# A change to a kernel

A Trainium2 kernel in raw Bass. Each change is traced through the code before it is run; then its result is given, and at the end why.

## The inputs

From the reference program:

~~~python
D_MODEL = 1024
BATCH = 1
SEQ = 128
DEPTH = 2
DEC_BATCH = 1
DEC_SEQ = 512
PAST_LEN = 128
GRID_W = 64
N_EVEN = (DEPTH + 1) // 2
N_ODD = DEPTH // 2
NA_HEADS = 8
NA_HEAD_DIM = 64
NA_ROWS = 8
NA_COLS = 16
MLA_HEADS = 8
MLA_Q_RANK = 384
MLA_KV_RANK = 256
MLA_NOPE_DIM = 64
MLA_ROPE_DIM = 32
MLA_V_DIM = 64
RET_HEADS = 4
RET_DK = D_MODEL // RET_HEADS
RET_DV = 2 * D_MODEL // RET_HEADS
RET_CHUNK = 128
FFN_DIM = ((8 * D_MODEL // 3 + 127) // 128) * 128
N_MOD = 9
Q_BLOCK = 128
ROPE_BASE = 10000.0
EPS = 1e-6
NA_WIDTH = NA_HEADS * NA_HEAD_DIM
MLA_OUT = MLA_HEADS * MLA_V_DIM
EVEN_IN = 3 * NA_WIDTH + MLA_Q_RANK + MLA_KV_RANK + MLA_ROPE_DIM
RET_IN = 2 * RET_HEADS * RET_DK + 3 * RET_HEADS * RET_DV
kernel_name = 'hybrid_diffusion_na_mla_retention_step'
_drawn_inputs = setup_inputs
def setup_inputs(seed: int = 0) -> dict:
    key = jax.random.key(seed)
    ks = iter(jax.random.split(key, 32))
    f32 = jnp.float32
    D = D_MODEL
    def nrm(shape, scale):
        return jax.random.normal(next(ks), shape, f32) * scale
    base_decay = jnp.log(1.0 - 2.0 ** (-5.0 - jnp.arange(RET_HEADS, dtype=f32)))
    return {
        'x_prompt': nrm((BATCH, SEQ, D), 1.0),
        'x_sample': nrm((DEC_BATCH, DEC_SEQ, D), 1.0),
        'c': nrm((DEC_BATCH, D), 1.0),
        'cache_na_k': nrm((DEC_BATCH, N_EVEN, PAST_LEN, NA_HEADS, NA_HEAD_DIM), 1.0),
        'cache_na_v': nrm((DEC_BATCH, N_EVEN, PAST_LEN, NA_HEADS, NA_HEAD_DIM), 1.0),
        'cache_mla_ckv': nrm((DEC_BATCH, N_EVEN, PAST_LEN, MLA_KV_RANK), 1.0),
        'cache_mla_krope': nrm((DEC_BATCH, N_EVEN, PAST_LEN, MLA_ROPE_DIM), 1.0),
        'state_ret': nrm((DEC_BATCH, N_ODD, 2, RET_HEADS, RET_DK, RET_DV), 0.5),
        'c_ctx': nrm((D,), 1.0),
        'norm_g': 1.0 + nrm((DEPTH, 3, D), 0.05),
        'ada_w': nrm((DEPTH, D, N_MOD * D), 0.5 * D ** -0.5),
        'ada_b': nrm((DEPTH, N_MOD * D), 0.02),
        'ffn_w13': nrm((DEPTH, 2, D, 2 * FFN_DIM), D ** -0.5),
        'ffn_w2': nrm((DEPTH, 2, FFN_DIM, D), FFN_DIM ** -0.5),
        'mix_w_in': nrm((N_EVEN, D, EVEN_IN), D ** -0.5),
        'mla_q_norm': 1.0 + nrm((N_EVEN, MLA_Q_RANK), 0.05),
        'mla_kv_norm': 1.0 + nrm((N_EVEN, MLA_KV_RANK), 0.05),
        'mla_w_uq': nrm((N_EVEN, MLA_Q_RANK, MLA_HEADS * (MLA_NOPE_DIM + MLA_ROPE_DIM)), MLA_Q_RANK ** -0.5),
        'mla_w_ukv': nrm((N_EVEN, MLA_KV_RANK, MLA_HEADS * (MLA_NOPE_DIM + MLA_V_DIM)), MLA_KV_RANK ** -0.5),
        'na_rpb': nrm((N_EVEN, NA_HEADS, 2 * NA_ROWS - 1, 2 * NA_COLS - 1), 0.05),
        'mix_w_out': nrm((N_EVEN, NA_WIDTH + MLA_OUT, D), (NA_WIDTH + MLA_OUT) ** -0.5),
        'ret_w_in': nrm((N_ODD, D, RET_IN), D ** -0.5),
        'ret_log_decay': base_decay[None, None, :] * (1.0 + nrm((N_ODD, 2, RET_HEADS), 0.1)),
        'ret_w_out': nrm((N_ODD, RET_HEADS * RET_DV, D), (RET_HEADS * RET_DV) ** -0.5),
        'final_norm_g': 1.0 + nrm((D,), 0.05),
    }
def setup_inputs(seed=0):
    import zlib
    import numpy as np
    out = dict(_drawn_inputs(seed))
    spreads = {}
    factors = {'cache_na_k': 3.336,
     'cache_mla_ckv': 6.46,
     'cache_mla_krope': 8.0,
     'mla_q_norm': 8.0,
     'na_rpb': 64.0}
    for name, (base, spread) in spreads.items():
        noise = np.random.default_rng([zlib.crc32(name.encode()), seed]).standard_normal(out[name].shape)
        drawn = base * np.exp(spread * noise) if base else spread * noise
        out[name] = __import__('jax').numpy.asarray(drawn.astype(out[name].dtype))
    for name, factor in factors.items():
        out[name] = (out[name] * factor).astype(out[name].dtype)
    return out
~~~

## The kernel

This version passes the check below. Parts that the changes do not touch are left out, as marked.

~~~python
import math
from contextlib import ExitStack
import numpy as np
import concourse.bass as bass
from concourse import mybir
D = 1024
P = 128
KD = D // P
NCTX, NLAT, PAST = 128, 512, 128
T = NCTX + NLAT
HT = T // 2
NT = T // P
# ... lines 13 to 16 left out
RH, DK, DV = 4, 256, 512
F = 2816
FT = F // P
ROUNDS = (6, 6, 6, 4)
LAST = len(ROUNDS) - 1
NMOD = 9
EPS = 1e-6
RING = 4
LEAD = 2
BW = 1024
F0 = [sum(ROUNDS[:r]) for r in range(len(ROUNDS))]
PER = [BW // (nf * P) for nf in ROUNDS]
RB = [2 * F0[r] + sum(KD // per for per in PER[:r]) for r in range(len(ROUNDS))]
FFN_BLOCKS = 2 * FT + sum(KD // per for per in PER)
CLASSIC = (4, 2, 2, 2)
T_PAIR = (1, 0, 0, 0)
EM_BLOCKS = 31
# ... lines 34 to 41 left out
ADA_FFN = [sum(ADA_UP[q]) + ADA_GATE[q] + sum(ADA_DN[q]) for q in range(4)]
# ... lines 43 to 45 left out
FFN_AT = [0, FFN_BLOCKS + EM_BLOCKS, 2 * FFN_BLOCKS + EM_BLOCKS,
          3 * FFN_BLOCKS + EM_BLOCKS + RH * RET_HEAD_BLOCKS]
EM_AT = FFN_BLOCKS
RET_AT = 3 * FFN_BLOCKS + EM_BLOCKS
# ... lines 50 to 56 stand in the diff
NA_WINDOW = {1: (0, 192), 2: (64, 256), 3: (192, 256), 4: (320, 192)}
NA_CHUNKS = {1: [(0, 0), (64, 6), (192, 4)], 2: [(0, 1), (128, 2), (256, 4)],
# ... lines 59 to 66 left out
class Head:
    def __init__(self, hd):
        self.qk = RET_AT + (16 + RET_HEAD_BLOCKS * (hd - 1) if hd else 0)
# ... lines 70 to 86 stand in the diff
    return 0 if k == 0 else 1 + (k - 1) % 2
def summed(nn, k, h=0):
    return SQ_ADDS[nn] + (k if k < MH[nn] else k + h * (KD - MH[nn]))
# ... lines 90 to 94 left out
FFN_X = [0, 48, 80, 144]
EM_X, RET_X = 32, 112
def pair_block(q, r, u):
    return FFN_AT[q] + RB[r] + 2 * u
def down_block(q, r, m):
    return FFN_AT[q] + RB[r] + 2 * ROUNDS[r] + m // PER[r]
# ... lines 101 to 106 left out
def seventh(q, f):
    return sum(FT - c for c in CLASSIC[:q]) + f - CLASSIC[q]
def weight_slots(q, shift):
    last_use = {}
    for n in range(FFN_AT[q] - RING, FFN_AT[q]):
        for half in range(2):
            last_use[2 * ((n + shift) % RING) + half] = (n, ("block", n))
    slot, after = {}, {}
    at, turn = 2 * ((FFN_AT[q] + shift) % RING), FFN_AT[NFFN] + 1
# ... lines 116 to 137 left out
    for hd in range(RH):
# ... lines 139 to 160 left out
def build(nc, a):
# ... lines 162 to 164 left out
    with ctx:
# ... lines 166 to 313 left out
        wt_load = [sem(f"wt_load{i}") for i in range(RING)]
        wt_hi, wt_lo = sem("wt_hi"), sem("wt_lo")
        wt_free = sem("wt_free")
# ... lines 317 to 331 left out
        x_h0, dn_half = sem("x_h0"), sem("dn_half")
        n_var, n_pow, n_diag, n_rb = sem("n_var"), sem("n_pow"), sem("n_diag"), sem("n_rb")
# ... lines 334 to 357 left out
        r_rope, r_ev, r_kt, r_ktev = sem("r_rope"), sem("r_ev"), sem("r_kt"), sem("r_ktev")
# ... lines 359 to 367 left out
        SLOTS, AFTER, SHIFT = [], [], [0]
        for q in range(NFFN):
            slot, after, shift = weight_slots(q, SHIFT[-1])
# ... lines 371 to 380 left out
        def done(n):
            return n + RING + 1
        def raw_of(kind, n):
            return raw[:, PLACE[(kind, n)] % RING, :]
        def loaded(engine, kind, n):
            at = PLACE[(kind, n)]
            engine.wait_ge(wt_load[at % RING], 16 * (at // RING + 1))
# ... lines 388 to 401 left out
        def wait_slot(engine, q, key):
            kind, *user = AFTER[q][key]
            if kind == "block":
                engine.wait_ge(wt_free, done(user[0]))
            elif user[1] < 5:
                engine.wait_ge(left_free, 5 * user[0] + user[1] + 1)
            else:
                engine.wait_ge(wt_free, done(user[2] + user[1] - 5))
# ... lines 410 to 445 left out
        def _(sp):
# ... lines 447 to 455 left out
            for i, (kind, n) in enumerate(ORDER):
# ... lines 457 to 463 left out
                if kind == "w":
                    cols = block_cols(n)
                    sp.dma_start(raw[:, i % RING, 0:cols], a["ws"][n][:, 0:cols]).then_inc(wt_load[i % RING], 16)
                else:
                    sp.dma_start(raw[:, i % RING, :], a["ada"][2 * KD + n]).then_inc(wt_load[i % RING], 16)
# ... lines 469 to 474 left out
            sp.wait_ge(r_sxout, 16 * 2 * RH)
        @block.gpsimd
        def _(pool):
            def add_square(nn, k, h):
                pool.wait_ge(sq_done, squared(nn, k, h or 0))
                if summed(nn, k, h or 0) > 1:
                    pool.wait_ge(sq_add, summed(nn, k, h or 0) - 1)
                acc_sq, new_sq = ((tmp_q[:, i, :] if h is None else half_of(tmp_q[:, i, :], h))
                                  for i in (0, sq_slot(k)))
                pool.tensor_tensor(acc_sq, acc_sq, new_sq, ALU.add).then_inc(sq_add, 1)
# ... lines 485 to 488 left out
            def norm_pow(nn):
                if nn:
                    for k in range(1, MH[nn]):
                        add_square(nn, k, None)
                    for k in range(MH[nn], KD):
# ... lines 494 to 503 stand in the diff
                    add_square(nn, KD - 1, 1)
                    if low:
# ... lines 506 to 511 stand in the diff
                pool.wait_ge(h_hi, chunk(nn, h, k))
# ... lines 513 to 534 left out
            pool.wait_ge(wt_free, done(pair_block(0, LAST, ROUNDS[LAST] - 1) + 1))
# ... lines 536 to 579 left out
            for hd in range(RH):
# ... lines 581 to 584 left out
                for i, (t, s, reads, makes) in enumerate(STEPS):
                    g = NSTEP * hd + i
                    if reads:
                        def q_decay(j, tt, ss):
                            if j == 0:
                                pool.wait_ge(r_tab, 4 * hd + 4)
                                pool.wait_ge(r_rope, 4 * hd + 4)
# ... lines 592 to 627 left out
        def _(act):
            def split(n, slot=None):
                if n >= NBLOCKS:
                    return
                loaded(act, "w", n)
                act.wait_ge(wt_free, n + 1)
                act.activation(w2[:, slot_of(n), 0, :], raw_of("w", n), ACT.Copy).then_inc(wt_hi, 1)
# ... lines 635 to 654 left out
            def norm_sq(k, nn, ready, h=None):
                if not nn:
                    act.wait_ge(x_ld[k // 2], 16)
                elif h == 0:
                    act.wait_ge(x_h0, X_H0[nn] + k - MH[nn] + 1)
                else:
                    act.wait_ge(x_upd, ready + k + 1)
                if k >= 3:
                    act.wait_ge(sq_add, summed(nn, k - 2, h or 0))
                elif nn:
# ... lines 665 to 669 left out
            def after_chunk(nn, h, k, ready):
                if nn and h == 0 and k == 2:
# ... lines 672 to 683 stand in the diff
                        if nn in NORM_BEFORE:
                            for c0, c1, st in half_parts(h):
                                ins = act.activation(h_value(h, k)[:, c0 - h * HT:c1 - h * HT], tmp_u[:, k % 4, c0:c1],
                                                     ACT.Identity, bias=mod[:, NMOD * l + 3 * s, k, st:st + 1])
                            ins.then_inc(h_val, 1)
                            act.wait_ge(h_val, 16 * NORM_BEFORE.index(nn) + 8 * h + k + 1)
                            act.activation(half_of(h2[:, k, 0, :], h), h_value(h, k), ACT.Copy).then_inc(h_hi, 1)
                            after_chunk(nn, h, k, ready)
                            continue
                        odd = k % 2
                        for c0, c1, st in half_parts(h):
                            ins = act.activation(tmp_u[:, k % 4, c0:c1] if odd else h2[:, k, 0, c0:c1],
                                                 tmp_u[:, k % 4, c0:c1], ACT.Identity,
                                                 bias=mod[:, NMOD * l + 3 * s, k, st:st + 1])
                        if odd:
                            ins.then_inc(h_sum, 1)
                            act.wait_ge(h_sum, 8 * (nn == 4) + 4 * h + k // 2 + 1)
                            ins = act.activation(half_of(h2[:, k, 0, :], h), half_of(tmp_u[:, k % 4, :], h), ACT.Copy)
                        ins.then_inc(h_hi, 1)
# ... lines 703 to 710 stand in the diff
            def first_result(sg, s):
                act.wait_ge(left_free, 5 * sg + 1)
# ... lines 713 to 718 left out
            def first_pairs(q, r, u):
# ... lines 720 to 726 left out
                elif seven:
# ... lines 728 to 733 left out
                act.wait_ge(wt_free, done(n + 1))
# ... lines 735 to 754 left out
            def seven_products(q, r, u):
# ... lines 756 to 784 left out
                act.wait_ge(wt_free, done(n))
# ... lines 786 to 793 left out
            def ffn(q):
                nn, n0, xb = NORM_AFTER[q], down_block(q, LAST, 0), FFN_X[q] + 8 * LAST
# ... lines 796 to 810 left out
                        for m in range(7):
                            left_high(q, f, n, m)
# ... lines 813 to 826 stand in the diff
            act.activation(sc.rearrange("p k s -> p (k s)"), cc, ACT.Silu).then_inc(sc_done, 1)
            for b in range(4, ADA1, 2):
                act.dma_start(ada1[b // 2], a["ada"][b:b + 2].rearrange("b p c -> p b c")
                              ).then_inc(ada1_load[b // 2], 16)
            for k in range(MH[0]):
                norm_sq(k, 0, 0)
            for h in range(2):
                for k in range(MH[0], KD):
                    norm_sq(k, 0, 0, h)
            for j in range(2):
                act.wait_ge(ada_op, 16 * (j + 1))
                act.activation(acc[0:2, j, :], bank2(j)[0:2, :], ACT.Copy).then_inc(ada_rowc, 1)
                if j == 0:
# ... lines 840 to 846 stand in the diff
            act.wait_ge(h_lo, 16)
# ... lines 848 to 851 left out
            for e in range(13):
                if e:
                    split(n0 + e + LEAD, (n0 + e + LEAD) % RING)
                act.wait_ge(wt_free, done(n0 + e))
                src = pair(EM_PAIR[e])
# ... lines 857 to 873 left out
            for j in range(5):
                split(n0 + 13 + j + LEAD, (n0 + 13 + j + LEAD) % RING)
            act.wait_ge(wt_free, done(n0 + 13))
# ... lines 877 to 921 left out
            def o_part(p, base):
                act.wait_ge(pv_mm, 10 * (base + p) + 10)
                if p == 0:
                    act.wait_ge(wt_free, done(n0 + 21))
# ... lines 926 to 929 left out
            for t in range(len(V_AT)):
                if t < len(V_AT) - 1:
                    act.wait_ge(v_mm, t + 1)
                else:
                    act.wait_ge(wt_free, done(n0 + 17))
# ... lines 935 to 962 left out
            split(n0 + 22 + LEAD, (n0 + 22 + LEAD) % RING)
            for t in range(6):
                if t < 5:
                    act.wait_ge(vb_mm, t + 1)
                else:
                    act.wait_ge(wt_free, done(n0 + 22))
                act.activation(va[:, t, :], ps[:, 2 + t, :], ACT.Copy).then_inc(vb_ev, 1)
            for p in range(4):
                n = n0 + 23 + p
                split(n + LEAD, (n + LEAD) % RING)
# ... lines 973 to 976 left out
                act.wait_ge(wt_free, done(n))
# ... lines 978 to 987 left out
            pt_evac(2 * NU - 1)
# ... lines 989 to 1001 stand in the diff
            act.wait_ge(st_mm, 10)
# ... lines 1003 to 1007 left out
            def lead(n):
                split(n + LEAD, (n + LEAD) % RING)
            def begin(hd):
                if hd:
                    lead(HEADS[hd].qk)
                lead(HEADS[hd].qk + 1)
# ... lines 1014 to 1018 left out
                for s in range(2):
                    c = s * RH + hd
                    act.activation(rtab[:, s, :], rcon[:, s, :], ACT.Exp, scale=lgn[:, c:c + 1]).then_inc(r_tab, 1)
                for s in range(2):
                    c = s * RH + hd
# ... lines 1024 to 1026 left out
                lead(HEADS[hd].qk + 2)
                lead(HEADS[hd].qk + 3)
            begin(0)
            for hd in range(RH):
                H = HEADS[hd]
                for u in range(4):
                    lead(H.v + u)
                act.wait_ge(wt_free, done(H.v + 3))
                for t in range(NT):
                    act.activation(rv[:, t, :], ps[:, H.banks[t], :], ACT.Copy).then_inc(r_ev, 1)
                act.wait_ge(r_tab, 4 * hd + 4)
                for s in range(2):
                    for u in range(4):
                        lead((H.gb if s else H.gf) + u)
                        for t in RET_KT[u] if s == 0 else ():
                            act.wait_ge(r_kt, NT * hd + t + 1)
                            for d in range(2):
                                ins = act.activation(rkt[:, d, t, :], ps[:, 5 + t % 3, 0:DK], ACT.Copy,
                                                     scale=kdec[:, d * RH + hd:d * RH + hd + 1])
                            ins.then_inc(r_ktev, 1)
                    act.wait_ge(wt_free, done((H.gb if s else H.gf) + 3))
                    for t in range(NT):
                        act.activation(rg[:, s, t, :], ps[:, (5 + t) % 8 if s else H.banks[t], :], ACT.Silu
# ... lines 1050 to 1060 left out
                if hd + 1 < RH:
                    begin(hd + 1)
                act.wait_ge(r_yc, hd + 1)
                act.activation(g2[:, 0:4, 0, 0:NCTX], ps[:, 0, :].rearrange("p (j t) -> p j t", j=4), ACT.Copy)
                for j in range(4):
# ... lines 1066 to 1078 stand in the diff
        @block.vector
        def _(dve):
# ... lines 1081 to 1085 left out
            def split(n):
                if n < NBLOCKS:
                    dve.wait_ge(wt_hi, n + 1)
                    slot, cols = slot_of(n), block_cols(n)
                    dve.tensor_tensor(w2[:, slot, 1, 0:cols], raw_of("w", n)[:, 0:cols],
                                      w2[:, slot, 0, 0:cols].bitcast(fp32), ALU.subtract).then_inc(wt_lo, 1)
# ... lines 1092 to 1126 left out
            def half_diag(nn, h):
                dve.wait_ge(n_pow, 2 * nn + h + 1)
                dve.tensor_tensor(hdiag[0:ST], ident[0:ST, 0:ST].rearrange("p (o c) -> p o c", o=1)
                                  .to_broadcast([ST, NS, ST]),
                                  nrs[0:ST, NS * h:NS * h + NS].rearrange("p (t o) -> p t o", o=1)
                                  .to_broadcast([ST, NS, ST]), ALU.mult).then_inc(n_diag, 1)
# ... lines 1133 to 1137 left out
            def half_lines(nn, h, l, s, after):
                xn = x_cols if nn < 2 else x
                dve.wait_ge(n_rb, 2 * nn + h + 1)
                for k in range(KD + 2):
                    if k < KD:
                        if k >= 4 and nn in NORM_BEFORE:
                            dve.wait_ge(h_val, 16 * NORM_BEFORE.index(nn) + 8 * h + k - 3)
                        elif k >= 4:
                            low_done(dve, nn, h, k - 4)
                        for c0, c1, st in half_parts(h):
                            ins = dve.scalar_tensor_tensor(tmp_u[:, k % 4, c0:c1], xn[:, k, c0:c1], amul[:, k, st:st + 1],
                                                           pair(2)[:, c0:c1], ALU.mult, ALU.mult)
                        ins.then_inc(n_u, 1)
                    if k >= 2 and k % 2 == 0:
                        dve.wait_ge(h_hi, chunk(nn, h, k - 2))
                        if nn in NORM_BEFORE:
                            ins = dve.tensor_tensor(half_of(h2[:, k - 2, 1, :], h), h_value(h, k - 2),
                                                    half_of(h2[:, k - 2, 0, :], h).bitcast(fp32), ALU.subtract)
                        for c0, c1, st in half_parts(h) if nn not in NORM_BEFORE else ():
                            ins = dve.scalar_tensor_tensor(h2[:, k - 2, 1, c0:c1], tmp_u[:, (k - 2) % 4, c0:c1],
                                                           mod[:, NMOD * l + 3 * s, k - 2, st:st + 1],
                                                           h2[:, k - 2, 0, c0:c1].bitcast(fp32), ALU.add, ALU.subtract)
                        ins.then_inc(h_lo, 1)
                    if k in after:
                        after[k]()
            def half_out(h, after):
                dve.wait_ge(n_rb, 12 + h + 1)
                for k in range(KD):
# ... lines 1166 to 1168 left out
                    if k in after:
                        after[k]()
            def add_half(m, h, pr, g, count):
                xn = x_cols if count <= EM_X else x
                if count > 8:
                    dve.wait_ge(x_upd, count - 8)
                for c0, c1, st in half_parts(h):
# ... lines 1176 to 1191 stand in the diff
                    dve.wait_ge(x_upd, count - 8)
                for part, st in ((ctx_of, 0), (lat_of, 1)):
# ... lines 1194 to 1310 left out
            def seven_products(q, r, u):
# ... lines 1312 to 1318 left out
                def first_half_out(f, n, s):
                    dve.wait_ge(wt_free, done(n + 1))
# ... lines 1321 to 1383 left out
            def ffn(q, l, s):
                nn, n0, xb = NORM_AFTER[q], down_block(q, LAST, 0), FFN_X[q] + 8 * LAST
                for r, nf in enumerate(ROUNDS):
# ... lines 1387 to 1398 left out
                    for m in range(KD):
                        d = down_block(q, r, m)
                        dve.wait_ge(wt_free, done(d))
# ... lines 1402 to 1404 left out
                        elif nxt[1] < CLASSIC[q]:
                            if m < 6:
                                split(nxt[2] + m - 4)
                        elif m == 4:
                            left_low(*nxt, 0)
                            left_first_sum(*nxt)
                        elif m == 5:
# ... lines 1412 to 1415 left out
                        elif m == 6:
# ... lines 1417 to 1422 left out
                        ada_blocks(int(m < ADA_DN[q][r]))
# ... lines 1424 to 1430 stand in the diff
                            dve.wait_ge(wt_free, done(n0 + j))
                            add_to_x(m, m % 3, gate, xb + m + 1)
                            ada_blocks(int(m < ADA_DN[q][LAST]))
                        else:
                            dve.wait_ge(dn_half, DN[nn] + m - MH[nn] + 1)
                            add_half(m, 0, m % 3, gate, xb + m + 1)
                def add1(m):
                    if m % 2:
                        dve.wait_ge(wt_free, done(n0 + m // 2))
# ... lines 1440 to 1446 stand in the diff
            NORM_LS = [(0, 1), (1, 0), (1, 1)]
            def last_projection(nn, n0, out_at, g, xb, l, s):
# ... lines 1449 to 1455 stand in the diff
                            add_to_x(m, (m + 1) % 3, g, xb + m + 1)
                        else:
                            dve.wait_ge(dn_half, DN[nn] + m - MH[nn] + 1)
                            add_half(m, 0, (m + 1) % 3, g, xb + m + 1)
                def add1(m):
                    if m % 2:
                        dve.wait_ge(wt_free, done(out_at + m // 2))
# ... lines 1463 to 1469 stand in the diff
            for k in range(1, MH[0]):
# ... lines 1471 to 1474 left out
            for h in range(2):
                for k in range(MH[0], KD):
# ... lines 1477 to 1492 left out
            half_lines(0, 0, 0, 0, {1: shift_out})
            half_lines(0, 1, 0, 0, {3: lambda: split(2)})
# ... lines 1495 to 1520 left out
            dve.wait_ge(wt_free, done(n0 + 13))
# ... lines 1522 to 1596 left out
            for j in range(4):
                split(n0 + 18 + j + LEAD)
                dve.wait_ge(wt_free, done(n0 + 18 + j))
# ... lines 1600 to 1635 left out
            def rotate(dst, e, scaled, count, pr):
# ... lines 1637 to 1652 left out
                dve.tensor_tensor(lat_of(dst), lat_of(dst), rtmp, ALU.add
                                  ).then_inc(r_rope, 1)
                dve.wait_ge(r_rope, count)
            def query_key(hd, e):
# ... lines 1657 to 1659 left out
                dve.wait_ge(wt_free, done(n))
# ... lines 1661 to 1665 left out
            for hd in range(RH):
                H = HEADS[hd]
# ... lines 1668 to 1734 left out
                for j in range(4):
                    n = H.out + j
                    split(n + LEAD)
                    dve.wait_ge(wt_free, done(n))
# ... lines 1739 to 1742 left out
        def _(pe):
            def have(n, i=None):
                pe.wait_ge(wt_lo, n + 1 if i is None else i * RING + (n + 1))
            def ch_tile(n, pr, rhs, cols=P, kts=KD, base=0, width=HT, start_wait=None, free=True):
                slot = slot_of(n)
                for k in range(kts):
                    if start_wait:
                        start_wait(k)
                    for wi, ri in ((0, 0), (0, 1), (1, 0)):
                        for half in range(2):
                            at = base + k * cols
                            mm = pe.matmul(pair_half(pr, half, width),
                                           w2[:, slot, wi, at:at + cols], rhs(k, ri)[:, half * width:(half + 1) * width],
                                           start=(k == 0 and wi == 0 and ri == 0),
                                           stop=(k == kts - 1 and wi == 1))
                if free:
                    mm.then_inc(wt_free, 1)
                return mm
            def ch_tiles(ns, prs, h_wait):
                for k in range(KD):
                    h_wait(k)
                    for n, pr in zip(ns, prs):
# ... lines 1765 to 1770 left out
                        if k == KD - 1:
                            mm.then_inc(wt_free, 1)
            def of_h(k, ri):
# ... lines 1774 to 1788 left out
            def half_rb(nn, h):
                pe.wait_ge(n_diag, 2 * nn + h + 1)
                pe.matmul(pair_half(2, h), ones[0:ST, :], hdiag[0:ST].rearrange("p t c -> p (t c)"),
                          start=True, stop=True).then_inc(n_rb, 1)
            def halves(ns, prs, nn):
                for h in range(2):
# ... lines 1795 to 1801 stand in the diff
                            for wi, ri in ((0, 0), (0, 1), (1, 0)):
                                mm = pe.matmul(pair_half(pr, h), w2[:, slot_of(n), wi, k * P:(k + 1) * P],
                                               half_of(h2[:, k, ri, :], h), start=(k == 0 and wi == 0 and ri == 0),
                                               stop=(k == KD - 1 and wi == 1))
                            if h and k == KD - 1:
                                mm.then_inc(wt_free, 1)
# ... lines 1808 to 1820 left out
            def seven_products(q, r, u):
                f, n, s = F0[r] + u, pair_block(q, r, u), u % 2
                sg, first = seventh(q, f), f == CLASSIC[q]
                def multiply(m, bank, rhs, start):
                    if m < 5:
                        pe.wait_ge(left_lo, 5 * sg + m + 1)
                    else:
                        have(n + m - 5)
# ... lines 1829 to 1835 left out
                    mm.then_inc(left_free if m < 5 else wt_free, 1)
# ... lines 1837 to 1864 left out
            def first_two(q, r):
                nf = ROUNDS[r]
                pe.wait_ge(up_free, FT * q + F0[r] + nf + 1)
                for m in range(2):
                    have(down_block(q, r, m))
                    down_part(q, r, m, m, 0, nf - 1)
            def ffn(q, nn):
                for r, nf in enumerate(ROUNDS):
                    for u in range(nf):
# ... lines 1874 to 1881 left out
                        if f == 0:
                            halves((n, n + 1), (0, 1), nn)
# ... lines 1884 to 1888 left out
                    for m in range(KD):
                        have(down_block(q, r, m))
                        if m >= 4:
                            pe.wait_ge(x_upd, FFN_X[q] + 8 * r + m - 3)
                        down_part(q, r, m, m % 4, nf - 1 if m < 2 else 0, nf).then_inc(wt_free, 1)
                nn, n0, xb, nf = NORM_AFTER[q], down_block(q, LAST, 0), FFN_X[q] + 8 * LAST, ROUNDS[LAST]
                for m in range(MH[nn]):
                    have(n0 + m // 2)
                    if m >= 3:
                        pe.wait_ge(x_upd, xb + m - 2)
                    mm = down_part(q, LAST, m, m % 3, nf - 1 if m < 2 else 0, nf)
                    if m % 2:
                        mm.then_inc(wt_free, 1)
                for h in range(2):
# ... lines 1903 to 1917 stand in the diff
                if q == 3:
                    half_sum(6, 1)
                    half_rb(6, 1)
            NORM_AFTER = [1, 3, 4, 6]
# ... lines 1922 to 1945 left out
            half_rb(0, 1)
# ... lines 1947 to 1955 stand in the diff
                ch_tile(n0 + e, EM_PAIR[e], of_h)
                j = e - 6
# ... lines 1958 to 1966 left out
            def tok_tiles(n_first, blocks, src, ktot, tiles, bank_of, wait_of, ones_tile=tok_tile, after=None,
                          tile_done=None):
                for u in range(blocks):
                    n = n_first + u
                    have(n)
# ... lines 1972 to 1982 left out
                    mm.then_inc(wt_free, 1)
# ... lines 1984 to 2069 left out
            tok_tiles(n0 + 14, 4, of_h, KD, range(len(V_AT)), lambda t: V_BANK[t], v_wait,
# ... lines 2071 to 2073 left out
            def out_proj(n, xb, lag, lo, pairs=None, before_last_pair=None):
                for j in range(4):
                    have(n + j)
                    for v in range(2):
                        m = 2 * j + v
                        if m >= lag:
                            pe.wait_ge(x_upd, xb + m - lag + 1)
                        if m == 3 and before_last_pair is not None:
                            before_last_pair()
                        pr = pairs[m % lag] if pairs is not None else (m + 1) % lag
                        mm = ch_tile(n + j, pr, of_g, kts=4, base=v * 4 * P, free=False, start_wait=(
                            lambda k: pe.wait_ge(o_lo, lo + k + 1)) if m == 0 else None)
                    mm.then_inc(wt_free, 1)
            def last_out_proj(n, xb, lo, nn):
                for m in range(MH[nn]):
                    j, v = divmod(m, 2)
                    have(n + j)
                    if m >= 3:
                        pe.wait_ge(x_upd, xb + m - 2)
                    mm = ch_tile(n + j, (m + 1) % 3, of_g, kts=4, base=v * 4 * P, free=False, start_wait=(
                        lambda k: pe.wait_ge(o_lo, lo + k + 1)) if m == 0 else None)
                    if v:
                        mm.then_inc(wt_free, 1)
                for h in range(2):
                    for m in range(MH[nn], KD):
# ... lines 2099 to 2113 stand in the diff
            out_proj(n0 + 18, EM_X, 4, 0)
            def ckv_tile(ap, t):
# ... lines 2116 to 2118 left out
            tok_tiles(n0 + 22, 1, lambda k, ri: ckv2[:, k, ri, :], 2, range(6), lambda t: 2 + t,
                      lambda t: pe.wait_ge(x_upd, EM_X + 5 + t // 2), ckv_tile, None, vb_mm)
            pe.wait_ge(c_lo, 5)
            for p in range(4):
                n = n0 + 23 + p
                have(n)
                for c in range(3 * p, 3 * p + 3):
                    if c == 0:
                        pe.wait_ge(x_upd, EM_X + 8)
                    elif c < 4:
# ... lines 2129 to 2136 left out
                    if c % 3 < 2:
                        ch_tile(n, c % 4, lambda k, ri: cq2[:, k, ri, :], kts=3, base=c % 3 * 3 * P, free=False
                                ).then_inc(mp_mm, 1)
                    else:
                        ch_tile(n, c % 4, lambda k, ri: ckv2[:, k, ri, :], kts=2, base=6 * P, width=(PAST + T) // 2)
# ... lines 2142 to 2145 left out
                        score_mm(NU, False)
            attend(NU, 2 * NU, False)
# ... lines 2148 to 2163 stand in the diff
                def transposed_keys(t):
                    pe.wait_ge(r_rope, 4 * hd + 4)
# ... lines 2166 to 2180 left out
                def between(u):
                    for t in RET_KT[u]:
                        transposed_keys(t)
                    for t in RET_AT_TILES[u]:
                        chunk_scores(t)
                tok_tiles(H.gf, 4, of_h, KD, range(NT), lambda t: H.banks[t],
                          lambda t: pe.wait_ge(r_ev, 15 * hd + t + 1), after=between)
                def gb_wait(t):
                    if t < 3:
                        pe.wait_ge(r_atev, NT * (hd + 1))
                    else:
                        pe.wait_ge(r_ev, 15 * hd + 5 + H.banks.index((5 + t) % 8) + 1)
                tok_tiles(H.gb, 4, of_h, KD, range(NT), lambda t: (5 + t) % 8, gb_wait)
# ... lines 2194 to 2227 left out
                def next_query_key(e):
# ... lines 2229 to 2231 left out
                    if e == 3:
                        pe.wait_ge(r_rope, 4 * (hd + 1) + 3)
                    ch_tile(HEADS[hd + 1].qk + e, HEADS[hd + 1].pairs[e], of_h)
                last = hd == RH - 1
                if not last:
                    for e in range(3):
                        next_query_key(e)
                    pe.wait_ge(r_rope, 4 * (hd + 1) + 2)
# ... lines 2240 to 2248 left out
                if not last:
                    next_query_key(3)
                    out_proj(H.out, RET_X + 8 * hd, 4, 8 + 4 * hd, RET_PAIRS,
                             lambda: pe.wait_ge(r_rope, 4 * (hd + 1) + 4))
# ... lines 2253 to 2422 left out
~~~

## The check

Each version is built for the chip and then run in the instruction-level simulator with its race detector on. The run must end, and the outputs must be finite and agree with the reference within bounds. A version can fail by a data race, a semaphore race, a deadlock, NaN or inf, wrong values, a read of memory that it has not written, or a refusal by the build. The simulator fills memory that was never written with NaN and refuses most reads of bytes that still belong to an earlier tile. The race detector takes semaphore waits and drains, with what follows from them, as order. Queue order serves between TensorE's matmuls and transposes, except in the row-tile case below; on another engine it does not order a compute instruction's write after an earlier compute instruction's read, whatever the distance. It also counts as data races, when nothing orders them, two engines on one PSUM bank and 32-partition quadrant, reads included; two matmuls from different row tiles of one tiling mode into one bank and quadrant; and two Pool instructions in which different Q7 cores both read or both write the same 16 partitions, the cores being counted from each operand's start partition. A wait on an engine's compute instruction covers its earlier compute instructions. Most reads of SBUF or PSUM bytes last written under another tensor's name are refused, padding included.

## Change 1, to the kernel above

~~~diff
--- before.py
+++ after.py
@@ -50,7 +50,7 @@
 NBLOCKS = 4 * FFN_BLOCKS + EM_BLOCKS + RH * RET_HEAD_BLOCKS
 NFFN = len(FFN_AT)
 FFN_AT.append(NBLOCKS)
-EM_PAIR = [0, 1, 2, 3, 0] + [(e - 4) % 3 for e in range(5, 14)]
+EM_PAIR = [0, 1, 3, 2, 0] + [(e - 4) % 3 for e in range(5, 14)]
 V_BANK = [2, 3, 4, 5, 6, 7]
 V_AT = [0, NCTX, NCTX + 64, NCTX + 192, NCTX + 320, NCTX + 384]
 V_OF = [None, 0, 1, 2, 3, 5]
@@ -70,17 +70,16 @@
         self.v = self.qk + (8 if hd else 4)
         self.gf, self.gb = self.v + 4, self.v + 8
         self.out = RET_AT + 16 + RET_HEAD_BLOCKS * hd + (4 if hd < RH - 1 else 0)
-        self.pairs = [0, 2, 1, 1] if hd else [0, 1, 2, 3]
+        self.pairs = [0, 2, 1, 1] if hd else [0, 1, 3, 2]
         self.banks = [0, 1, 4, 2, 3] if hd else [0, 1, 2, 3, 4]
 HEADS = [Head(hd) for hd in range(RH)]
-MH = [5, 4, 4, 4, 4, 4, 4]
+MH = [5, 3, 3, 3, 3, 3, 3]
 ST = 80
 NS = HT // ST
 SQ_DONE = [sum(MH[n] + 2 * (KD - MH[n]) for n in range(nn)) for nn in range(8)]
 SQ_ADDS = [sum(MH[n] - 1 + 2 * (KD - MH[n]) for n in range(nn)) for nn in range(8)]
 X_H0 = [0] + [sum(KD - MH[n] for n in range(1, nn)) for nn in range(1, 8)]
-DN = [0] + [sum((KD - MH[n]) * (1 if MH[n] == 5 else 2) - (0 if MH[n] == 5 else 2) for n in range(1, nn))
-            for nn in range(1, 8)]
+DN = [0] + [sum(KD - MH[n] + 2 for n in range(1, nn)) for nn in range(1, 8)]
 def squared(nn, k, h=0):
     return SQ_DONE[nn] + (k + 1 if k < MH[nn] else MH[nn] + k - MH[nn] + 1 + h * (KD - MH[nn]))
 def sq_slot(k):
@@ -494,10 +493,13 @@
                         add_square(nn, k, 0)
                 else:
                     pool.wait_ge(const_ld, 144)
+                if nn:
+                    add_square(nn, MH[nn], 1)
                 half_pow(nn, 0)
                 if nn:
                     low = nn < KD - 2
-                    for k in range(MH[nn], KD - 1):
+                    pool.wait_ge(n_diag, 2 * nn + 1)
+                    for k in range(MH[nn] + 1, KD - 1):
                         add_square(nn, k, 1)
                     if low:
                         low_part(nn, 0, 1)
@@ -506,6 +508,7 @@
                         low_part(nn, 0, 3)
                 half_pow(nn, 1)
                 if nn and low:
+                    pool.wait_ge(n_diag, 2 * nn + 2)
                     for h, k in ((0, 5), (0, 7), (1, 1), (1, 3), (1, 5), (1, 7)):
                         low_part(nn, h, k)
             def low_part(nn, h, k):
@@ -672,12 +675,13 @@
                     norm_sq(KD - 1, nn, ready, 1)
                 if not nn and h and k == 0:
                     split(2)
-            def norm_tail(nn, ready, l, s, between, early=lambda: None):
+            def norm_tail(nn, ready, l, s, second=lambda: None, third=lambda: None):
                 if nn:
+                    second()
                     for k in range(MH[nn], KD - 1):
                         norm_sq(k, nn, ready, 1)
-                        if k == MH[nn]:
-                            between()
+                        if k == 4:
+                            third()
                 for h in range(2):
                     for k in range(KD if l is not None else 0):
                         act.wait_ge(n_u, chunk(nn, h, k))
@@ -703,8 +707,6 @@
                         after_chunk(nn, h, k, ready)
                     if nn and l is None and h == 0:
                         norm_sq(KD - 1, nn, ready, 1)
-                    if nn and h == 0:
-                        early()
             def row_silu(row, count):
                 act.wait_ge(crow_ld, 16 * count)
                 act.activation(row, row, ACT.Silu).then_inc(crow_done, 1)
@@ -813,14 +815,14 @@
                 if q == 0:
                     row_silu(crow_em, 2)
                 for j in range(4):
-                    if j >= 2:
+                    if j == 2:
                         split(n0 + j + LEAD)
                     if j:
                         for m in (2 * j - 2, 2 * j - 1):
                             norm_sq(m, nn, xb, 0 if m >= MH[nn] else None)
                 for m in (6, 7):
                     norm_sq(m, nn, xb, 0)
-                norm_tail(nn, xb, *NORM_LS[q], lambda: None, lambda: split(n0 + 4 + LEAD))
+                norm_tail(nn, xb, *NORM_LS[q], lambda: split(n0 + 3 + LEAD), lambda: split(n0 + 4 + LEAD))
             NORM_LS = [(0, 1), (1, 0), (1, 1), (None, None)]
             NORM_AFTER = [1, 3, 4, 6]
             act.wait_ge(cc_ld, 16)
@@ -840,7 +842,7 @@
                     split(0, 0)
                     split(1, 1)
             act.wait_ge(ada_ev, 2)
-            norm_tail(0, 0, 0, 0, None)
+            norm_tail(0, 0, 0, 0)
             ffn(0)
             n0 = EM_AT
             act.wait_ge(st_mm, 4)
@@ -989,13 +991,14 @@
             o_part(3, 4)
             for j in range(4):
                 n = n0 + 27 + j
-                split(n + LEAD, (n + LEAD) % RING)
+                if j < 3:
+                    split(n + LEAD, (n + LEAD) % RING)
                 if j >= 1:
                     for m in (2 * j - 2, 2 * j - 1):
                         norm_sq(m, 2, EM_X + 8, 0 if m >= MH[2] else None)
             for m in (6, 7):
                 norm_sq(m, 2, EM_X + 8, 0)
-            norm_tail(2, EM_X + 8, 0, 2, lambda: None,
+            norm_tail(2, EM_X + 8, 0, 2, lambda: split(FFN_AT[1] + 1, (FFN_AT[1] + 1) % RING),
                       lambda: split(FFN_AT[1] + LEAD, (FFN_AT[1] + LEAD) % RING))
             ffn(1)
             ffn(2)
@@ -1066,13 +1069,14 @@
                     act.wait_ge(r_yt, 4 * hd + j + 1)
                     act.activation(lat_of(g2[:, j, 0, :]), ps[:, 4 + j, :], ACT.Copy).then_inc(o_hi, 1)
                 for j in range(4):
-                    lead(H.out + j)
+                    if hd < RH - 1 or j < 3:
+                        lead(H.out + j)
                     if hd == RH - 1 and j >= 1:
                         for m in (2 * j - 2, 2 * j - 1):
                             norm_sq(m, 5, RET_X + 8 * hd, 0 if m >= MH[5] else None)
             for m in (6, 7):
                 norm_sq(m, 5, RET_X + 8 * (RH - 1), 0)
-            norm_tail(5, RET_X + 8 * (RH - 1), 1, 2, lambda: None,
+            norm_tail(5, RET_X + 8 * (RH - 1), 1, 2, lambda: split(FFN_AT[3] + 1, (FFN_AT[3] + 1) % RING),
                       lambda: split(FFN_AT[3] + LEAD, (FFN_AT[3] + LEAD) % RING))
             act.wait_ge(r_sxout, 16 * 2 * RH)
             ffn(3)
@@ -1176,16 +1180,17 @@
                     ins = dve.scalar_tensor_tensor(xn[:, m, c0:c1], pair(pr)[:, c0:c1], g[:, m, st:st + 1],
                                                    xn[:, m, c0:c1], ALU.mult, ALU.add)
                 ins.then_inc(x_upd if h else x_h0, 1)
-            def norm_tail(nn, add1, between, lines, early):
-                add1(MH[nn])
-                if MH[nn] == 4:
-                    add1(5)
+            def norm_tail(nn, add1, second, lines, third):
+                add1(3)
+                second()
+                add1(4)
+                add1(5)
                 half_var(nn, 0)
-                between()
+                third()
                 half_diag(nn, 0)
                 add1(6)
                 lines(0, {2: lambda: add1(KD - 1), 5: lambda: half_var(nn, 1), 7: lambda: half_diag(nn, 1)})
-                lines(1, {3: early})
+                lines(1, {})
             def add_to_x(m, pr, g, count):
                 xn = x_cols if count <= EM_X else x
                 if count > 8:
@@ -1424,7 +1429,7 @@
                 if q < 3:
                     norm_scale(*NORM_LS[q])
                 for j in range(4):
-                    if j >= 2:
+                    if j == 2:
                         split(n0 + j + LEAD)
                     for m in (2 * j, 2 * j + 1):
                         if m < MH[nn]:
@@ -1440,7 +1445,7 @@
                     else:
                         dve.wait_ge(dn_half, DN[nn] + KD - MH[nn] + m // 2 - 1)
                     add_half(m, 1, m % 3, gate, xb + m + 1)
-                norm_tail(nn, add1, lambda: None,
+                norm_tail(nn, add1, lambda: split(n0 + 3 + LEAD),
                           half_out if q == 3 else lambda h, after: half_lines(nn, h, *NORM_LS[q], after),
                           lambda: split(n0 + 4 + LEAD))
             NORM_AFTER = [1, 3, 4, 6]
@@ -1449,7 +1454,8 @@
                 norm_scale(l, s)
                 for j in range(4):
                     n = out_at + j
-                    split(n + LEAD)
+                    if j < 3:
+                        split(n + LEAD)
                     for m in (2 * j, 2 * j + 1):
                         if m < MH[nn]:
                             dve.wait_ge(wt_free, done(n))
@@ -1463,7 +1469,7 @@
                     else:
                         dve.wait_ge(dn_half, DN[nn] + KD - MH[nn] + m // 2 - 1)
                     add_half(m, 1, (m + 1) % 3, g, xb + m + 1)
-                norm_tail(nn, add1, lambda: None, lambda h, after: half_lines(nn, h, l, s, after),
+                norm_tail(nn, add1, lambda: split(out_at + 3 + LEAD), lambda h, after: half_lines(nn, h, l, s, after),
                           lambda: split(out_at + 4 + LEAD))
             for c, s in enumerate([wt_free] * RING + [up_free] * 2 + [g_lo] * 2):
                 dve.memset(rinv[:, c:c + 1] if c < 4 else rsum[:, c - 4:c - 3], 0.0).then_inc(s, 1)
@@ -1795,7 +1801,7 @@
                     for k in range(KD):
                         if nn and h == 0 and k == 3:
                             half_sum(nn, 1)
-                        if nn and h == 0 and k == KD - 1:
+                        if nn and h == 0 and k == KD - len(ns):
                             half_rb(nn, 1)
                         low_done(pe, nn, h, k)
                         for n, pr in zip(ns, prs):
@@ -1903,15 +1909,15 @@
                     for m in range(MH[nn], KD):
                         if h == 0:
                             have(n0 + m // 2)
-                            if m < KD - 1:
+                            if m < MH[nn] + 3:
                                 pe.wait_ge(x_upd, xb + m - 2)
                             else:
-                                pe.wait_ge(x_h0, X_H0[nn] + 1)
-                        elif m == KD - 1:
+                                pe.wait_ge(x_h0, X_H0[nn] + m - 2 - MH[nn])
+                        elif m >= MH[nn] + 3:
                             pe.wait_ge(x_upd, xb + m - 2)
                         mm = down_part(q, LAST, m, m % 3, 0, nf, h, h + 1)
                         mm.then_inc(wt_free if h and m % 2 else dn_half, 1)
-                        if h and m == MH[nn] + 1:
+                        if h and m == 5:
                             half_sum(nn, 0)
                         elif h and m == KD - 2:
                             half_rb(nn, 0)
@@ -1947,9 +1953,9 @@
             row_to_columns(1)
             ffn(0, 0)
             n0 = EM_AT
-            have(n0 + 1)
-            halves((n0, n0 + 1), (0, 1), 1)
-            for e in range(2, 14):
+            have(n0 + 2)
+            halves((n0, n0 + 1, n0 + 2), EM_PAIR[0:3], 1)
+            for e in range(3, 14):
                 if e >= 4:
                     pe.wait_ge(em_ev, max(f for f in range(e) if EM_PAIR[f] == EM_PAIR[e]) + 1)
                 have(n0 + e)
@@ -2099,15 +2105,15 @@
                         j, v = divmod(m, 2)
                         if h == 0:
                             have(n + j)
-                            if m < KD - 1:
+                            if m < MH[nn] + 3:
                                 pe.wait_ge(x_upd, xb + m - 2)
                             else:
-                                pe.wait_ge(x_h0, X_H0[nn] + 1)
-                        elif m == KD - 1:
+                                pe.wait_ge(x_h0, X_H0[nn] + m - 2 - MH[nn])
+                        elif m >= MH[nn] + 3:
                             pe.wait_ge(x_upd, xb + m - 2)
                         mm = half_tile(slot_of(n + j), (m + 1) % 3, of_g, h, 4, v * 4 * P)
                         mm.then_inc(wt_free if h and v else dn_half, 1)
-                        if h and m == MH[nn] + 1:
+                        if h and m == 5:
                             half_sum(nn, 0)
                         elif h and m == KD - 2:
                             half_rb(nn, 0)
@@ -2148,16 +2154,15 @@
             last_out_proj(n0 + 27, EM_X + 8, 4, 2)
             ffn(1, 2)
             ffn(2, 3)
-            have(HEADS[0].qk + 1)
-            halves((HEADS[0].qk, HEADS[0].qk + 1), (0, 1), 4)
-            for e in range(2, 4):
-                have(HEADS[0].qk + e)
-                ch_tile(HEADS[0].qk + e, e, of_h)
+            have(HEADS[0].qk + 2)
+            halves([HEADS[0].qk + e for e in range(3)], HEADS[0].pairs[0:3], 4)
+            have(HEADS[0].qk + 3)
+            ch_tile(HEADS[0].qk + 3, HEADS[0].pairs[3], of_h)
             for hd in range(RH):
                 H = HEADS[hd]
                 def v_wait(t):
                     if hd == 0:
-                        pe.wait_ge(r_rope, t // 2 + 1)
+                        pe.wait_ge(r_rope, (1, 1, 2, 2, 4)[t])
                     else:
                         pe.wait_ge(x_upd, RET_X + 8 * (hd - 1) + (5, 5, 6, 8, 8)[t])
                 tok_tiles(H.v, 4, of_h, KD, range(NT), lambda t: H.banks[t], v_wait)
~~~

### Trace

1. Hunks in order.
- `EM_PAIR`: entries 2 and 3 swap, so block 2 uses PSUM pair 3 and block 3 uses pair 2.
- `Head.pairs` for head 0 becomes 0, 1, 3, 2. `MH` drops from 4 to 3 for norms 1 to 6. `DN` is rewritten (`dn_half` counts).
- Pool `norm_pow`: one square add moves ahead of `half_pow`, and two waits on `n_diag` are added.
- ACT `norm_tail`: `second`/`third` callbacks replace `between`/`early`. The splits in ffn, in the even projection and in the retention output move to match.
- DVE `norm_tail`: `add1(3)`, `second`, `add1(4)`, `add1(5)`, then `half_var`. The splits in `ffn` and `last_projection` move to match.
- PE `halves`: `half_rb` moves to k = KD - len(ns).
- PE last down projection and `last_out_proj`: the `x_upd`/`x_h0` thresholds are now written in terms of `MH`, and `half_sum` goes at m == 5.
- PE callers: `halves` over three blocks, and `v_wait` for head 0 changes.

2. `EM_PAIR` and `pairs`. `half_rb` writes `pair_half(2, h)` and `half_lines` reads `pair(2)`. Three blocks in `halves` now take pairs 0, 1 and 3, so none overlaps the broadcast in pair 2. The block moved to pair 2 comes after `halves`. Nothing collides in this choice.

3. `DN`. The PE increment is `mm.then_inc(wt_free if h and m % 2 else dn_half, 1)`. With `MH` = 3:
- h = 0 gives `dn_half` at m = 3, 4, 5, 6, 7, which is 5.
- h = 1 gives `dn_half` at m = 4 and 6, which is 2.

The total is 7, and `KD - MH[n] + 2` = 7. The first-half wait is `DN[nn] + m - MH[nn] + 1`, so m = 3 waits for 1 and m = 7 for 5. In `add1`, even m waits `DN[nn] + KD - MH[nn] + m // 2 - 1`: m = 4 gives 6 and m = 6 gives 7. These agree.

4. `wt_free` per block of the last round. Here `PER[LAST]` = 1024 // 512 = 2, so block n0 + j carries m = 2j and 2j + 1. The full-width loop `for m in range(MH[nn])` increments only under `if m % 2: mm.then_inc(wt_free, 1)`.
- Before the change, with `MH` = 4, m = 1 and m = 3 incremented there, completing n0 and n0 + 1.
- Now the loop runs m = 0, 1, 2, and only m = 1 increments. Block n0 + 1 is completed at m = 3 with h = 1.

The total for the round is still 4 (m = 1, then m = 3, 5, 7 in h = 1). What moved is the moment at which n0 + 1 counts as done.

5. Who waits for n0 + 1? In the DVE's `ffn` the loop is `for j in range(4)`, `for m in (2 * j, 2 * j + 1)`, `if m < MH[nn]:`, then `dve.wait_ge(wt_free, done(n0 + j))` and `add_to_x(m, m % 3, gate, xb + m + 1)`. By the hunk's line numbers, the `if` is line 1430 and the wait is the line directly below it, so no line is left out between them. Trips:
- j = 0, m = 0 and 1: wait `done(n0)` = n0 + 5, met by PE at m = 1. `x_upd` reaches xb + 1 and xb + 2.
- j = 1, m = 2: 2 < 3, so the wait is `done(n0 + 1)` = n0 + 6. By step 4 that value comes only with m = 3, h = 1.

6. Does PE reach m = 3, h = 1 without the DVE's add for m = 2? The PE order after m = 2 is h = 0, m = 3 to 7, with the new `if m < MH[nn] + 3: pe.wait_ge(x_upd, xb + m - 2)`:
- m = 3 waits xb + 1, met.
- m = 4 waits xb + 2, met.
- m = 5, with 5 < 6, waits xb + 3.

`add_to_x(2)` has the count xb + 3, and `x_upd` is raised once per full m, or once by the second half of `add_half`. Second halves come only in `add1` inside `norm_tail`, after the j loop. So xb + 3 needs the add for m = 2, and that add needs `wt_free` = n0 + 6. PE issues that increment only after it has passed this m = 5 wait.

7. Could `wt_free` already stand one higher? Its printed increments are the four initial memsets, one per finished block on PE, and none elsewhere. `done(n)` = n + RING + 1 is exactly the four initial counts plus blocks 0 to n. Some PE lines with block ends are left out, but a surplus would have to let the first DVE wait for `done(n0)` pass before the products of m = 0 and m = 1 in the passing version. That version passes with a race detector, so no surplus stands. PE issues in program order, so the later matmul cannot run ahead of the blocked wait. No ACT or Pool line printed raises `wt_free` or `x_upd`.

8. The cycle, then, is: PE at m = 5, h = 0 waits for `x_upd` = xb + 3, and DVE at m = 2 waits for `wt_free` = n0 + 6, which PE raises at m = 3, h = 1. No timing avoids it. It is first met at the end of `ffn(0)`, with nn = 1, n0 = `down_block(0, 3, 0)` and xb = 24.

9. `last_projection` has the same shape: `if m < MH[nn]: dve.wait_ge(wt_free, done(n))`, while `last_out_proj` increments under `if v:`, so m = 2 leaves its block open. Its m = 5 waits `xb + 3` too. That would stop norms 2 and 5 likewise, but the run does not get there.

10. Is anything changed before that point able to fail sooner? Norm 0 keeps `MH[0]` = 5. The ACT `norm_tail(0, 0, 0, 0)` never calls `second` or `third`, since both sit under `if nn`. Pool's early `add_square` is under `if nn`, and its `n_diag` waits are under `if nn` or `if nn and low`. `halves` for nn = 0 skips `half_sum` and `half_rb`. In the last round the DVE stops at j = 1, before the altered `if j == 2` split.

11. Remaining places, briefly. PE m = 6 and m = 7 in h = 0 wait `x_h0` at `X_H0[nn] + 1` and + 2, the first-half adds of m = 3 and m = 4, which are the previous users of those pairs under m % 3. The h = 1 waits for m = 6 and m = 7 are xb + 4 and xb + 5, from `add1(3)` and `add1(4)`. `half_sum` at m == 5 and Pool's new order lie past the stop. `v_wait`'s tuple follows head 0's banks: tile 4 in bank 4 belongs to pair 2, now the fourth block, and waits for 4.

12. Forecast: the version should stop in the first feed-forward's last round. Both sides of the cycle are printed, and it holds on every schedule, so it ranks above any later ordering question. No build rule is touched earlier by a new operand form. The expected failure is a deadlock between PE and DVE over `x_upd` and `wt_free`.

Verdict before the run: it deadlocks (chance of passing: 3 in 100).

### Result

The version deadlocked.

~~~text
DeadlockException: Deadlock detected!
simulate(): machine quiescent with 29 timeline(s) still parked — deadlock:
  core 0 I-1533: parked on SemWait { wait: SyncWait { sync_type: semaphore, id: 138, ant_name: Some("sq_done"), wait_mode: sem_ge_imm, wait_value: Some(14), wait_reg: None }, receive_overhead_ns: 8 }
  core 0 I-18914: parked on SemWait { wait: SyncWait { sync_type: semaphore, id: 137, ant_name: Some("x_upd"), wait_mode: sem_ge_imm, wait_value: Some(27), wait_reg: None }, receive_overhead_ns: 29 }
  core 0 I-3246: parked on SemWait { wait: SyncWait { sync_type: semaphore, id: 137, ant_name: Some("x_upd"), wait_mode: sem_ge_imm, wait_value: Some(27), wait_reg: None }, receive_overhead_ns: 4 }
  core 0 I-382: parked on SemWait { wait: SyncWait { sync_type: semaphore, id: 105, ant_name: Some("wt_lo"), wait_mode: sem_ge_imm, wait_value: Some(73), wait_reg: None }, receive_overhead_ns: 0 }
  core 0 I-8768: parked on SemWait { wait: SyncWait
~~~

## Trying a fix

Step 8 found this fault: the message's `x_upd` target 27 is xb + 3 with xb = 24, which the DVE's m = 2 add must supply. Its own wait, `wt_free` 74, lies beyond the cut. `last_projection` has step 9's same slip and is mended too.

~~~diff
--- before.py
+++ after.py
@@ -1434,5 +1434,8 @@
                     for m in (2 * j, 2 * j + 1):
                         if m < MH[nn]:
-                            dve.wait_ge(wt_free, done(n0 + j))
+                            if m == MH[nn] - 1:
+                                dve.wait_ge(dn_half, DN[nn] + 1)
+                            else:
+                                dve.wait_ge(wt_free, done(n0 + j))
                             add_to_x(m, m % 3, gate, xb + m + 1)
                             ada_blocks(int(m < ADA_DN[q][LAST]))
@@ -1459,5 +1462,8 @@
                     for m in (2 * j, 2 * j + 1):
                         if m < MH[nn]:
-                            dve.wait_ge(wt_free, done(n))
+                            if m == MH[nn] - 1:
+                                dve.wait_ge(dn_half, DN[nn] + 1)
+                            else:
+                                dve.wait_ge(wt_free, done(n))
                             add_to_x(m, (m + 1) % 3, g, xb + m + 1)
                         else:
~~~

`dn_half` reaches `DN[nn] + 1` with the product of m = 3, h = 0, which follows all products of m = 2 on PE and needs only `x_upd` xb + 1. The DVE's add for m = 2 can then proceed and release m = 5. No count changes and block release stays as it was. The remaining risk is a second fault in the new tail order or in the left-out users of pair 3, which this stop hid. Chance of passing: 80 in 100.

The patched version passed the check.

The run confirms that both waits are now met and that the new tail order passes; it was not run on a chip. The patch cures the deadlock but orders more than needed: the add for m = 2 also awaits m = 3's first half. "needs only `x_upd` xb + 1" is inexact: that product also needs `have` for block n0 + 1, already passed at m = 2. The body of `down_part` is left out, so that it holds no wait on the add for m = 2 rests on the run. The second hunk was not tested alone.

## Why change 1 failed

The rule comes from the code: a wait must not need an increment queued behind a wait that it feeds. Before the change `MH` = 4 protected these lines, since m = 3 was full width and signalled n0 + 1 before any half product. The hang page of the Trainium skill lists unsatisfiable semaphore waits as a cause, so a chip would hang too (not run).

The trace in hindsight. The forecast was right. Steps 4 to 6 decided it. Step 6 relied on left-out lines for the increment in `add_to_x`, and step 7 inferred that no surplus of `wt_free` exists; the deadlock and the pass of the patched version bear both out for this point. Step 9's fault, in `last_projection` and `last_out_proj`, was never reached in the failing version; the patched version changes that wait as well and runs past it.

To carry over. When a loop bound that splits full from half work changes, list which iterations still raise the shared block semaphore, and check that no waiter needs an increment queued behind a wait that only this waiter's later work can meet.
